# A change to a kernel

A Trainium2 kernel in raw Bass. Each change is traced through the code before it is run; then its result is given, and at the end why.

## The inputs

From the reference program:

~~~python
D_MODEL = 1024
BATCH = 1
SEQ = 1024
DEPTH = 2
N_HEADS = 8
HEAD_DIM = 64
ATT_WIDTH = N_HEADS * HEAD_DIM
POOL_GROUPS = 4
POOL_WIDTH = D_MODEL - ATT_WIDTH
POOL_GROUP_DIM = POOL_WIDTH // POOL_GROUPS
POOL_WINDOWS = (2, 4, 8, 16)
MIX_WIDTH = ATT_WIDTH + POOL_WIDTH
IN_WIDTH = 3 * ATT_WIDTH + POOL_WIDTH
DILATED_BRANCHES = ((128, 1), (512, 4), (2048, 16))
ROT_DIM = HEAD_DIM // 4
ROPE_THETA = 500000.0
N_EXPERT_GROUPS = 4
EXPERTS_PER_GROUP = 4
N_EXPERTS = N_EXPERT_GROUPS * EXPERTS_PER_GROUP
TOP_K_IN_GROUP = 2
D_EXPERT = D_MODEL // 4
RMS_EPS = 1e-6
NEG_INF = -1e30
kernel_name = "hybrid_dilated_attn_pool_hiermoe"
_drawn_inputs = setup_inputs
def setup_inputs(seed: int = 0) -> dict:
    key = jax.random.key(seed)
    ks = jax.random.split(key, 16)
    f32 = jnp.float32
    nrm = lambda k, shape: jax.random.normal(k, shape, dtype=f32)
    return {
        "x": nrm(ks[0], (BATCH, SEQ, D_MODEL)),
        "norm1_gain": 1.0 + 0.02 * nrm(ks[1], (DEPTH, D_MODEL)),
        "w_in": nrm(ks[2], (DEPTH, D_MODEL, IN_WIDTH)) * D_MODEL ** -0.5,
        "q_norm_gain": 1.0 + 0.02 * nrm(ks[3], (DEPTH, HEAD_DIM)),
        "k_norm_gain": 1.0 + 0.02 * nrm(ks[4], (DEPTH, HEAD_DIM)),
        "w_pool": nrm(ks[5], (DEPTH, POOL_GROUPS, POOL_GROUP_DIM, POOL_GROUP_DIM)) * POOL_GROUP_DIM ** -0.5,
        "pool_scale": 1.0 + 0.02 * nrm(ks[6], (DEPTH, POOL_WIDTH)),
        "w_out": nrm(ks[7], (DEPTH, MIX_WIDTH, D_MODEL)) * MIX_WIDTH ** -0.5,
        "norm2_gain": 1.0 + 0.02 * nrm(ks[8], (DEPTH, D_MODEL)),
        "w_group": nrm(ks[9], (DEPTH, D_MODEL, N_EXPERT_GROUPS)) * D_MODEL ** -0.5,
        "b_group": 0.01 * nrm(ks[10], (DEPTH, N_EXPERT_GROUPS)),
        "w_router": nrm(ks[11], (DEPTH, D_MODEL, N_EXPERTS)) * D_MODEL ** -0.5,
        "b_router": 0.01 * nrm(ks[12], (DEPTH, N_EXPERTS)),
        "w_gate": nrm(ks[13], (DEPTH, N_EXPERTS, D_MODEL, D_EXPERT)) * D_MODEL ** -0.5,
        "w_up": nrm(ks[14], (DEPTH, N_EXPERTS, D_MODEL, D_EXPERT)) * D_MODEL ** -0.5,
        "w_down": nrm(ks[15], (DEPTH, N_EXPERTS, D_EXPERT, D_MODEL)) * D_EXPERT ** -0.5,
    }
def setup_inputs(seed=0):
    import zlib
    import numpy as np
    out = dict(_drawn_inputs(seed))
    spreads = {}
    factors = {'q_norm_gain': 6.743, 'k_norm_gain': 8.0, 'b_group': 2.873, 'b_router': 4.261}
    for name, (base, spread) in spreads.items():
        noise = np.random.default_rng([zlib.crc32(name.encode()), seed]).standard_normal(out[name].shape)
        drawn = base * np.exp(spread * noise) if base else spread * noise
        out[name] = __import__('jax').numpy.asarray(drawn.astype(out[name].dtype))
    for name, factor in factors.items():
        out[name] = (out[name] * factor).astype(out[name].dtype)
    return out
~~~

## The kernel

This version passes the check below. Parts that the changes do not touch are left out, as marked.

~~~python
import math
from contextlib import ExitStack
import numpy as np
import concourse.bass as bass
from concourse import mybir
P = 128
DEPTH, SEQ, D = 2, 1024, 1024
HEADS, HD = 8, 64
ATT = HEADS * HD
NG, GD = 4, 128
POOL_WINDOWS = (2, 4, 8, 16)
BRANCHES = ((128, 1), (512, 4), (2048, 16))
ROT, THETA = HD // 4, 500000.0
EG, EPG = 4, 4
NE, FE = EG * EPG, 256
EPS = 1e-6
NEG = -1e30
T = SEQ // P
K = D // P
PAIRS = HEADS // 2
BLOCKS = (2 * SEQ - NE) // P + NE
ROWS = BLOCKS * P
# ... lines 23 to 26 left out
C_JJ = C_SIN + T * ROT
C_TOK = C_JJ + P
C_DESC = C_TOK + 2 * T
# ... lines 30 to 43 stand in the diff
    row = np.arange(P)[:, None]
    dist = (T - 1) * P + row - np.arange(SEQ)[None, :]
    count = np.zeros(dist.shape, np.int64)
# ... lines 47 to 53 left out
    ang = np.arange(SEQ, dtype=np.float32)[:, None] * inv_freq.astype(np.float32)[None, :]
    cos, sin = np.cos(ang).astype(np.float32), np.sin(ang).astype(np.float32)
    both = np.concatenate([cos, cos], 1), np.concatenate([-sin, sin], 1)
# ... lines 57 to 68 stand in the diff
    f16 = mybir.dt.float16
    f32, i32, bf16, f32r = mybir.dt.float32, mybir.dt.int32, mybir.dt.bfloat16, mybir.dt.float32r
    ALU, ACT, AX = mybir.AluOpType, mybir.ActivationFunctionType, mybir.AxisListType
    ds = bass.ds
    ctx = ExitStack()
    with ctx:
        def sb(name, shape, dt=f32):
            return ctx.enter_context(nc.sbuf_tensor(name, shape, dt))
        def sem(name):
# ... lines 78 to 84 stand in the diff
        AT_U = AT_V + T * ATT
        AT_K = AT_U + NG * (PAD + SEQ)
        AT_Q = AT_K + 4 * SEQ
        big_start = -(-nc.sbuf_base // 32) * 32
        big = sb("big", [P, AT_Q + 4 * SEQ])
# ... lines 90 to 98 left out
        A = sb("arena", [P, 8192])
        cst = sb("cst", [P, C_ALL])
        par_flat = sb("par_flat", [P, DEPTH * NPAR + K])
        par_all = par_flat[:, 0:DEPTH * NPAR].rearrange("p (l n) -> p l n", l=DEPTH)
        par = sb("par", [P, NPAR])
        wr_all = sb("wr_all", [P, DEPTH * K * NR + P])
# ... lines 105 to 113 stand in the diff
        qT = qT_r[:, :].rearrange("p (a s) -> p a s", a=PAIRS)
        kT = kT_r[:, :].rearrange("p (a s) -> p a s", a=PAIRS)
# ... lines 116 to 121 stand in the diff
        w_in_lo = [part(f"w_in_lo{i}", (2 * i + 1) * K * 512, K * 512) for i in range(2)]
        HALF_IN = K * 512 // 2
# ... lines 124 to 129 left out
        AT_E, E_GU, E_ALL = AT_V // 2, K * 2 * FE, K * 2 * FE + 2 * D
        assert AT_E + SLOTS * E_ALL <= AT_Q + 4 * SEQ
        w_gu = [big[:, AT_E + i * E_ALL:AT_E + i * E_ALL + E_GU].rearrange("p (k n) -> p k n", k=K)
# ... lines 133 to 139 stand in the diff
        xs = A[:, 0:D]
        sqz = A[:, 1024:1536].rearrange("p (h c) -> p h c", c=HD)
        rope = A[:, 1536:1792].rearrange("p (a h c) -> p a h c", a=2, h=HEADS)
# ... lines 143 to 152 left out
        prT = ring(3072, SEQ, inner=P)
        pr = ring(5120, SEQ)
        xs2 = ring(2048, D)
# ... lines 156 to 161 stand in the diff
        sg, act = A[:, 4096:4352], A[:, 4352:4608]
        aT = A[:, 4608:4864].rearrange("p (k n) -> p k n", n=P)
        y = ring(4864, D, RING)
# ... lines 165 to 168 left out
        x_ready = sem("x_ready")
        params = sem("params")
# ... lines 171 to 176 left out
        gain_in = sem("gain_in")
# ... lines 178 to 207 left out
        op_done = sem("op_done")
# ... lines 209 to 211 left out
        xt2_done = sem("xt2_done")
        h2T_ready = sem("h2T_ready")
        rt_done = sem("rt_done")
        logits = sem("logits")
        ge_ready = sem("ge_ready")
        ge_exp = sem("ge_exp")
        dm_ready = sem("dm_ready")
        dm_exp = sem("dm_exp")
        onehots = sem("onehots")
        ranks = sem("ranks")
        located = sem("located")
# ... lines 223 to 228 stand in the diff
        gu_done = sem("gu_done")
        silu_done = sem("silu_done")
        a_ready = sem("a_ready")
        a_t_done = sem("a_t_done")
        aT_ready = sem("aT_ready")
        dn_done = sem("dn_done")
        y0_ready = sem("y0_ready")
        y1_ready = sem("y1_ready")
        rows_t = sem("rows_t")
        rows_in = sem("rows_in")
# ... lines 239 to 256 stand in the diff
        class Chain:
            def __init__(self, eng, s):
                self.eng, self.s, self.n = eng, s, 0
            def link(self, ins):
                ins.then_inc(self.s, 1)
                self.n += 1
                self.eng.wait_ge(self.s, self.n)
            def restart(self):
                self.eng.sem_clear(self.s)
                self.n = 0
        def steps(eng, n, body, chain=None, ring=2, sure=0, maybe=None, begun=False):
            if not begun:
                body(0, 0, 0)
            loops = (n - 2) // ring
            for lo, hi in ((0, sure), (sure, loops)):
                if lo == hi:
                    continue
                if maybe and lo == sure:
                    body = maybe
                with eng.Fori(lo, hi) as j:
                    if chain:
                        chain.restart()
                    for i in range(1, ring + 1):
                        body(ring * j + i, i % ring, j + i // ring)
            if chain:
                chain.restart()
            for t in range(1 + ring * loops, n):
                body(t, t % ring, t // ring)
# ... lines 285 to 289 left out
        def first(t):
            return isinstance(t, int) and t == 0
        def last(t, n):
            return isinstance(t, int) and t == n - 1
        def spread(ap, n):
            return ap.unsqueeze(2).to_broadcast([ap.shape[0], ap.shape[1], n])
        places, at = {}, 6656
# ... lines 297 to 303 stand in the diff
        at = 0
        for name, n in (("tmp", 512), ("tmp2", 512), ("OH1", T * NE), ("OH2", T * NE), ("off", T * NE),
# ... lines 306 to 310 left out
        def R(name, inner=None):
            return places[name].rearrange("p (a b) -> p a b", b=inner) if inner else places[name]
# ... lines 313 to 315 left out
        def _(sp):
# ... lines 317 to 328 left out
            sp.wait_ge(s_ms, 2)
            with sp.Fori(0, DEPTH) as l:
                wout = w_out[ds(l, 1), :, :].rearrange("a (k p) n -> p (a k) n", p=P)
                sp.wait_ge(s_par, DEPTH * 4 * 16)
                used = sp.value_load(start_i[0:1, NE:NE + 1], min_val=2 * SEQ // P, max_val=BLOCKS)
                sp.wait_ge(dn_done, upto(l, BLOCKS, used - BLOCKS))
                load_in(l, 1, 2)
# ... lines 336 to 341 stand in the diff
                load_in(l, 3, 3)
                sp.wait_ge(z_done, upto(l, 4 * T, 4 * T - 1))
                for h in range(2):
                    sp.dma_start(w_o[h], wout[:, :, h * 512:(h + 1) * 512]).then_inc(s_wout[h], 16)
# ... lines 346 to 379 left out
        def _(pool):
# ... lines 381 to 390 left out
            for t in range(2, T):
                pool.dma_start(xr[:, t, :], x[0, t * P:(t + 1) * P, :]).then_inc(s_x[t], 16)
            for t in range(1, T):
                pool.wait_ge(s_x[t], 16)
                pool.sem_inc(x_ready, 1)
            pool.dma_start(cst[:, C_MASK:C_ID], consts[:, C_MASK:C_ID]).then_inc(s_mask, 16)
            pool.wait_ge(z_done, upto(0, 4 * T, 5))
            wr = wr_all[:, 0:DEPTH * K * NR].rearrange("p (l k n) -> p l k n", l=DEPTH, k=K)
            for l in range(DEPTH):
# ... lines 400 to 407 stand in the diff
                sA = W[:, 2, :, :].rearrange("p k n -> p (k n)")[:, 0:PAD + SEQ]
                sB = W[:, 2, :, :].rearrange("p k n -> p (k n)")[:, 1280:1280 + PAD + SEQ]
                pool.wait_ge(z_done, upto(l, 4 * T, 4 * T))
                pool.sem_inc(s_passed, 1)
# ... lines 412 to 414 left out
                def pool_group(g):
# ... lines 416 to 429 left out
                    ins = nc.gpsimd.tensor_tensor(out=u[:, PAD:], in0=src[:, PAD:], in1=u[:, PAD:],
# ... lines 431 to 449 left out
                pool.wait_ge(rows_known, upto(l, 1, 1))
                for i in range(2):
                    pool.wait_ge(s_tok[i], (l + 1) * (16 * (T // 2)) + 1)
                    pool.sem_inc(s_passed, 1)
                def load_rows(j, slot, m):
                    if not first(j):
                        pool.wait_ge(xtm_done, upto(l, BLOCKS, j - RING + 1))
                        pool.wait_ge(s_xg[slot], l * (16 * USES[slot]) + 16 * m)
                        pool.sem_inc(s_passed, 1)
                    ch.link(nc.gpsimd.tensor_copy(next_tok[:, slot:slot + 1], row_tok[:, ds(j, 1)]))
# ... lines 460 to 490 stand in the diff
                                   (b_router, BIAS_R + EG, NE)):
# ... lines 492 to 494 left out
            def square_x(l, t, par_):
                a_.wait_ge(x_ready, upto(l, T, t + 1))
# ... lines 497 to 520 left out
            with a_.Fori(0, DEPTH) as l:
# ... lines 522 to 540 left out
                def in_act(t, par_, h):
# ... lines 542 to 547 left out
                    if h == 0 and last(t, T):
                        in_high(l, 2)
# ... lines 550 to 557 stand in the diff
                    if h and last(t, T):
                        a_.wait_ge(xt_done, upto(l, 2 * T, 2 * T))
# ... lines 560 to 581 left out
                with a_.Fori(0, PAIRS) as p:
# ... lines 583 to 613 left out
                    for h in range(2):
                        a_.wait_ge(at_done, upto(l, 2 * PAIRS, p * 2 + h + 1))
                        sc.activation(attT[:, p, h * 512:(h + 1) * 512], ps[:, 4 + h, :], ACT.Copy).then_inc(at_ev, 1)
                ch.restart()
# ... lines 618 to 623 stand in the diff
                    sc.activation(cat_hi[par_][:, 0:4, :], attT[:, :, ds(t * P, P)], ACT.Copy)
                    sc.activation(cat_hi[par_][:, 4:8, :], poolT[:, :, ds(t * P, P)], ACT.Copy).then_inc(cat_top, 1)
# ... lines 626 to 629 left out
                def out_act(t, par_, m):
# ... lines 631 to 636 left out
                    sc.activation(st[:, 2 + par_:3 + par_], st[:, par_:par_ + 1], ACT.Sqrt,
                                      bias=eps, scale=1.0 / D).then_inc(sd2, 1)
# ... lines 639 to 641 left out
                sc.activation(R("ee"), R("ge"), ACT.Exp).then_inc(ge_exp, 1)
                a_.wait_ge(dm_ready, upto(l, 1, 1))
                sc.activation(R("e2"), R("dm"), ACT.Exp).then_inc(dm_exp, 1)
# ... lines 645 to 655 stand in the diff
                    if not first(t):
                        moe_down(t - 1, *before(slot, m))
                    a_.wait_ge(a_t_done, upto(l, BLOCKS, t + 1))
                    sc.activation(aT, ps[:, 3, 0:FE].rearrange("p (k c) -> p k c", c=P), ACT.Copy).then_inc(aT_ready, 1)
                def maybe_down(t, slot, m):
                    with a_.If(used > t):
                        a_.wait_ge(silu_done, upto(l, BLOCKS, t + 1))
                        a_.wait_ge(aT_ready, upto(l, BLOCKS, t + 1))
# ... lines 664 to 670 stand in the diff
                    with a_.Else():
                        maybe_down(t - 1, *before(slot, m))
                        a_.sem_inc(silu_done, 1)
                        a_.sem_inc(aT_ready, 1)
                a_.wait_ge(routed, upto(l, 1, 1))
                a_.sem_inc(s_passed, 1)
# ... lines 677 to 686 left out
        def _(dve):
            ve = nc.vector
# ... lines 689 to 695 stand in the diff
            def rsqrt(ss, sd, r, tmp, scale):
                ch.link(ve.tensor_scalar(tmp, ss, scale, EPS, ALU.mult, ALU.add))
# ... lines 698 to 702 left out
            def times_gain(dst, gain, banks, waited):
                for h in range(2):
                    ins = ve.tensor_tensor(out=dst[:, 4 * h:4 * h + 4, :],
# ... lines 706 to 708 left out
            def norm_x(l, t, par_):
                dve.wait_ge(sd1, upto(l, T, t + 1))
                r = st[:, 4 + par_:5 + par_]
                rsqrt(st[:, par_:par_ + 1], st[:, 2 + par_:3 + par_], r, st[:, 6:7], 1.0 / D)
                ve.tensor_copy(st[:, ds(128 + t, 1)], r)
                ve.tensor_scalar(xs, xr[:, t, :], r, None, ALU.mult).then_inc(xs_ready, 1)
# ... lines 715 to 719 left out
            def gain1(l, n, par_):
                dve.wait_ge(xt_done, upto(l, 2 * T, n + 1))
                hi, lo = hT_hi[par_], hT_lo[par_]
                for h in range(2):
                    ins = ve.tensor_tensor(out=hi[:, 4 * h:4 * h + 4, :],
                                           in0=ps[:, h, :].rearrange("p (a c) -> p a c", c=P),
                                           in1=spread(par[:, G1 + 4 * h:G1 + 4 * h + 4], P), op=ALU.mult)
                ch.link(ins)
                for k in range(K):
                    ins = ve.scalar_tensor_tensor(out=lo[:, k, :], in0=ps[:, k // 4, (k % 4) * P:(k % 4 + 1) * P],
                                                  scalar=par[:, G1 + k:G1 + k + 1], in1=hi[:, k, :].bitcast(f32),
                                                  op0=ALU.mult, op1=ALU.subtract)
                ins.then_inc(hT_ready, 1)
            def in_low(l, i):
                raw = raw_in[i].rearrange("p k n -> p (k n)")
                for g in range(2):
                    c = slice(g * HALF_IN, (g + 1) * HALF_IN)
                    dve.wait_ge(win_top, upto(l, 8, 2 * i + g + 1))
                    ve.tensor_tensor(out=w_in_lo[i % 2][:, c], in0=raw[:, c],
                                     in1=w_in_hi[i % 2][:, c].bitcast(f32), op=ALU.subtract).then_inc(win_split, 1)
# ... lines 740 to 756 left out
            def norm_qk(l, t, par_, h):
                n = h * T + t
                dve.wait_ge(sqz_done, upto(l, 2 * T, n + 1))
                ch.link(ve.tensor_reduce(st[:, 16:24], sqz, AX.X, ALU.add))
                ch.link(ve.tensor_scalar(st[:, 16:24], st[:, 16:24], 1.0 / HD, EPS, ALU.mult, ALU.add))
                dve.sem_inc(var_ready, 1)
                dve.wait_ge(sdz, upto(l, 2 * T, n + 1))
                r, tmp, var = st[:, 48:56], st[:, 96:104], st[:, 16:24]
                scale = HD ** -0.5 if h == 0 else 1.0
                ch.link(ve.reciprocal(r, st[:, 32:40]))
                ch.link(ve.tensor_tensor(out=tmp, in0=var, in1=r, op=ALU.mult))
                ch.link(ve.tensor_tensor(out=tmp, in0=tmp, in1=r, op=ALU.mult))
                ch.link(ve.tensor_scalar(tmp, tmp, -0.5 * scale, 1.5 * scale, ALU.mult, ALU.add))
                ch.link(ve.tensor_tensor(out=r, in0=tmp, in1=r, op=ALU.mult))
                z = zn[par_]
                if not first(t):
                    dve.wait_ge(tqk_done, upto(l, 3 * T, t - 1 if h == 0 else T + 2 * t - 3))
                elif h == 1:
                    dve.wait_ge(tqk_done, upto(l, 3 * T, T - 1))
                ve.tensor_tensor(out=z, in0=ps[:, 2 + 2 * par_, :].rearrange("p (h c) -> p h c", c=HD),
                                 in1=spread(r, HD), op=ALU.mult).then_inc(zqk_free, 1)
                dve.wait_ge(zqk_free, upto(l, 2 * T, n + 1))
                g = par[:, GQK + HD * h:GQK + HD * (h + 1)].unsqueeze(1).to_broadcast([P, HEADS, HD])
                ch.link(ve.tensor_tensor(out=z, in0=z, in1=g, op=ALU.mult))
                half = ROT // 2
                def table(at, lo, n):
                    return cst[:, ds(at + lo + t * ROT, n)].unsqueeze(1).to_broadcast([P, HEADS, n])
                ve.tensor_tensor(out=rope[:, 0, :, :], in0=z[:, :, 0:ROT], in1=table(C_COS, 0, ROT), op=ALU.mult)
                ve.tensor_tensor(out=rope[:, 1, :, 0:half], in0=z[:, :, half:ROT], in1=table(C_SIN, 0, half), op=ALU.mult)
                ch.link(ve.tensor_tensor(out=rope[:, 1, :, half:ROT], in0=z[:, :, 0:half],
                                         in1=table(C_SIN, half, half), op=ALU.mult))
                ve.tensor_tensor(out=z[:, :, 0:ROT], in0=rope[:, 0, :, :], in1=rope[:, 1, :, :], op=ALU.add).then_inc(qk_ready, 1)
# ... lines 789 to 797 left out
            with dve.Fori(0, DEPTH) as l:
# ... lines 799 to 866 left out
                def add_bias(t, par_):
                    dve.wait_ge(rt_done, upto(l, T, t + 1))
                    ve.tensor_tensor(out=R("lg", NR)[:, ds(t, 1), :],
                                         in0=ps[:, 6 + par_, 0:NR].unsqueeze(1),
                                         in1=par[:, BIAS_R:BIAS_R + NR].unsqueeze(1), op=ALU.add).then_inc(logits, 1)
                def gain2(t, par_):
                    dve.wait_ge(xt2_done, upto(l, T, t + 1))
                    times_gain(h2T[par_], par[:, G2:G2 + K], 4, h2T_ready)
                def cat_low(t, par_):
                    dve.wait_ge(cat_top, upto(l, T, t + 1))
                    for c, src in ((0, attT), (4, poolT)):
# ... lines 878 to 884 stand in the diff
                        cat_low(t + 1, 1 - par_)
                    if not first(t):
                        gain2(t - 1, 1 - par_)
                    dve.wait_ge(op_done, upto(l, T, t + 1))
                    ve.tensor_tensor(out=xr[:, t, :], in0=ps[:, 2 * par_:2 * par_ + 2, :].rearrange("p a c -> p (a c)"),
                                         in1=xr[:, t, :], op=ALU.add).then_inc(x_upd, 1)
# ... lines 891 to 904 left out
                def tt(out_, a, b, op):
                    ch.link(ve.tensor_tensor(out=out_, in0=a, in1=b, op=op))
# ... lines 907 to 931 left out
                ve.tensor_tensor(out=R("M"), in0=R("OH1"), in1=R("OH2"), op=ALU.add).then_inc(onehots, 1)
# ... lines 933 to 947 left out
                big = R("tmp")[:, 0:NE * T].rearrange("p (e t) -> p e t", t=T)
                tt(big, spread(R("cnt"), T), cst[:, C_THR:C_THR + T].unsqueeze(1).to_broadcast([P, NE, T]), ALU.is_gt)
                ch.link(ve.tensor_reduce(R("te"), big, AX.X, ALU.add))
                big = R("tmp")[:, 0:NE * NE].rearrange("p (e f) -> p e f", f=NE)
# ... lines 952 to 955 left out
                ch.link(ve.scalar_tensor_tensor(out=base, in0=R("start").unsqueeze(1).to_broadcast([P, T, NE]),
                                                scalar=float(P), in1=off, op0=ALU.mult, op1=ALU.add))
                ch.link(ve.tensor_tensor(out=R("base"), in0=ps[:, 0, 0:T * NE], in1=R("base"), op=ALU.add))
                for k, OH in enumerate(("OH1", "OH2")):
# ... lines 960 to 966 stand in the diff
                ch.link(ve.tensor_reduce(R("blk"), R("tmp", 32), AX.X, ALU.add))
                ch.link(ve.tensor_scalar(R("blk"), R("blk"), -1.0, None, ALU.add))
                tt(R("tmp2", 32), spread(R("blk"), 32), count, ALU.is_equal)
                tt(in_block, R("tmp2", 32), spread(cst[:, C_TOK:C_TOK + 2 * T], 32), ALU.mult)
                ch.link(ve.scalar_tensor_tensor(out=R("posf"), in0=R("blk"), scalar=-float(P), in1=R("posf"),
                                                op0=ALU.mult, op1=ALU.add))
                for k in range(2):
                    ve.tensor_tensor(out=in_row[:, k * T:(k + 1) * T, :], in0=spread(R("posf")[:, k * T:(k + 1) * T], P),
# ... lines 975 to 981 stand in the diff
                big = R("tmp3").rearrange("p (j e) -> p j e", e=NE)
                tt(big, cst[:, C_JJ:C_JJ + 32].unsqueeze(2).to_broadcast([P, 32, NE]),
                   R("start").unsqueeze(1).to_broadcast([P, 32, NE]), ALU.is_ge)
                ch.link(ve.tensor_reduce(R("bef"), big, AX.X, ALU.add))
# ... lines 986 to 1006 stand in the diff
                    with dve.If(used > t):
                        y_evac(t, slot, m)
                        dve.wait_ge(a_ready, upto(l, BLOCKS, t + 1))
                        if not last(t, BLOCKS):
                            dve.wait_ge(xgT_ready, upto(l, BLOCKS, t + 2))
                        dve.wait_ge(y0_ready, upto(l, BLOCKS, t + 1))
                        dve.sem_inc(s_passed, 1)
                    with dve.Else():
                        dve.sem_inc(y0_ready, 1)
                def maybe_dve(t, slot, m):
                    with dve.If(used > t):
                        moe_dve(t, slot, m)
                    with dve.Else():
                        maybe_evac(t - 1, *before(slot, m))
                        if not last(t, BLOCKS):
                            dve.sem_inc(xgT_ready, 1)
                        dve.sem_inc(a_ready, 1)
# ... lines 1024 to 1056 stand in the diff
            te.transpose(ps[:, 7, 0:DEPTH * GQK], par_rows, ident[0:DEPTH * GQK, 0:DEPTH * GQK]).then_inc(rows_t, 1)
            def transposes(bank, srcs):
                for i, src in enumerate(srcs):
                    ins = te.transpose(ps[:, bank + i // 4, (i % 4) * P:(i % 4 + 1) * P], src, ident)
# ... lines 1061 to 1063 left out
            with pe.Fori(0, DEPTH) as l:
# ... lines 1065 to 1067 left out
                def z(par_, i, split):
                    hi = w_in_hi[i].rearrange("p (k n) -> p k n", k=K)
                    lo = w_in_lo[i].rearrange("p (k n) -> p k n", k=K)
                    for k in range(K):
                        if split is not None and k % (K // 2) == 0:
                            pe.wait_ge(win_split, upto(l, 8, 2 * split + k // (K // 2) + 1))
                        for n, (a, b) in enumerate(((hT_hi, hi), (hT_hi, lo), (hT_lo, hi))):
                            ins = te.matmul(ps[:, 2 + 2 * par_ + i, :], a[par_][:, k, :], b[:, k, :],
# ... lines 1076 to 1222 left out
                for k in range(2):
                    pe.wait_ge(located, upto(l, 2, k + 1))
                    for c in range(k * T, (k + 1) * T):
                        ins = te.matmul(ps[:, 2, 0:32], in_row[:, c, :], in_block[:, c, :],
# ... lines 1227 to 1239 left out
                def gate_up(t):
                    at = weights(t)
                    for k in range(K):
                        ins = te.matmul(ps[:, 2, :], xgT[:, k, :], big[:, ds(at + k * 2 * FE, 2 * FE)],
                                        start=k == 0, stop=k == K - 1)
                    ins.then_inc(gu_done, 1)
                def down(t):
                    pe.wait_ge(aT_ready, upto(l, BLOCKS, t + 1))
                    if not first(t):
                        pe.wait_ge(y0_ready, upto(l, BLOCKS, t))
                        pe.wait_ge(y1_ready, upto(l, BLOCKS, t))
                    pe.sem_inc(s_passed, 1)
                    at = weights(t)
                    for h in range(2):
                        for k in range(2):
                            ins = te.matmul(ps[:, 4 + h, :], aT[:, k, :], big[:, ds(at + (E_GU + k * D + 512 * h), 512)],
# ... lines 1256 to 1261 stand in the diff
                    if not first(t):
                        pe.wait_ge(a_ready, upto(l, BLOCKS, t))
                    pe.sem_inc(s_passed, 1)
# ... lines 1265 to 1293 left out
def kernel(**inputs):
    import concourse.bacc as bacc
    from concourse.bass_utils import run_bass_kernel_spmd
    nc = bacc.Bacc("TRN2", target_bir_lowering=False, num_devices=1)
    arrays = {n: np.ascontiguousarray(inputs[n]) for n in _INS}
# ... lines 1299 to 1305 stand in the diff
~~~

## The check

Each version is built for the chip and then run in the instruction-level simulator with its race detector on. The run must end, and the outputs must be finite and agree with the reference within bounds. A version can fail by a data race, a semaphore race, a deadlock, NaN or inf, wrong values, a read of memory that it has not written, or a refusal by the build. The simulator fills memory that was never written with NaN and refuses most reads of bytes that still belong to an earlier tile. The race detector takes semaphore waits and drains, with what follows from them, as order. Queue order serves between TensorE's matmuls and transposes, except in the row-tile case below; on another engine it does not order a compute instruction's write after an earlier compute instruction's read, whatever the distance. It also counts as data races, when nothing orders them, two engines on one PSUM bank and 32-partition quadrant, reads included; two matmuls from different row tiles of one tiling mode into one bank and quadrant; and two Pool instructions in which different Q7 cores both read or both write the same 16 partitions, the cores being counted from each operand's start partition. A wait on an engine's compute instruction covers its earlier compute instructions. Most reads of SBUF or PSUM bytes last written under another tensor's name are refused, padding included.

## Change 1, to the kernel above

~~~diff
--- before.py
+++ after.py
@@ -30,14 +30,16 @@
 C_THR = C_DESC + 4
 C_LT = C_THR + T
 C_INV = C_LT + NE * NE
-C_ALL = C_INV + 16
+C_SPARE = C_INV + 16
+C_ALL = C_SPARE + 32
 G1, G2, PSC = 0, K, 2 * K
 GQK = 2 * K + NG
 BIAS_R = GQK + 2 * HD
 NPAR = BIAS_R + NR
 RING = 3
-GATHS = 4
 SLOTS = 4
+AHEAD = 5
+OUT_ROWS = SEQ + ROWS
 BIAS = BLOCKS
 def shape_constants():
     c = np.zeros((P, C_ALL), np.float32)
@@ -57,12 +59,13 @@
     for at, table in zip((C_COS, C_SIN), both):
         c[:, at:at + T * ROT] = table.reshape(T, P, ROT).transpose(1, 0, 2).reshape(P, T * ROT)
     c[:, C_JJ:C_JJ + P] = np.arange(P)
-    c[:, C_TOK:C_TOK + 2 * T] = np.tile(P * np.arange(T), 2)[None, :] + row
+    c[:, C_TOK:C_TOK + 2 * T] = np.tile(P * np.arange(T), 2)[None, :] + row + 1
     c[:, C_DESC:C_DESC + 4] = 4 - np.arange(4)
     c[:, C_THR:C_THR + T] = np.where(np.arange(T) > 0, P * np.arange(T), -1)
     e = np.arange(NE)
     c[:, C_LT:C_LT + NE * NE] = (e[None, :] < e[:, None]).reshape(-1)
     c[:, C_INV:C_INV + 16] = 1.0 / (1.0 + np.arange(16))
+    c[:, C_SPARE:C_SPARE + 32] = SEQ + 1 + P * np.minimum(np.arange(32), BLOCKS - 1)[None, :] + row
     return c
 def trunk(nc, x, norm1_gain, w_in, q_norm_gain, k_norm_gain, w_pool, pool_scale, w_out,
           norm2_gain, w_group, b_group, w_router, b_router, w_gate, w_up, w_down, consts, out):
@@ -78,7 +81,6 @@
             return ctx.enter_context(nc.semaphore(name))
         ctx.enter_context(nc.allow_non_contiguous_dma(reason="small parameters, once"))
         token_rows = nc.dram_tensor("token_rows", (SEQ, D), f32, kind="Internal").ap()
-        y_table = nc.dram_tensor("y_table", (ROWS, D), f32, kind="Internal").ap()
         xr = sb("x_res", [P, T, D])
         PAD = 16
         AT_V = 4 * K * 512
@@ -105,9 +107,9 @@
         wpool = sb("wpool", [P, NG, GD])
         st = sb("st", [P, 160])
         gate_w = sb("gate_w", [P, 2, T])
-        pos_i = sb("pos_i", [P, 2, T], i32)
         row_tok = sb("row_tok", [P, 32], i32)
         next_tok = sb("next_tok", [P, RING], i32)
+        next_dst = sb("next_dst", [P, RING], i32)
         block_e = sb("block_e", [P, 32], i32)
         start_i = sb("start_i", [P, NE + 1], i32)
         ps = ctx.enter_context(nc.psum_tensor("ps", [P, 8, 512], f32))
@@ -116,6 +118,10 @@
         attT, poolT = qT, kT
         v = v_r[:, :].rearrange("p (t c) -> p t c", t=T)
         u_flat = big[:, AT_U:AT_U + K * 512]
+        gate_bits = xr[:, 0, 0:6 * T].bitcast(i32).rearrange("p (k c) -> p k c", k=3)
+        list_bits = xr[:, 0, 64:160].bitcast(i32).rearrange("p (k b) -> p k b", k=3)
+        list_gate = xr[:, 0, 160:192]
+        row_dst = xr[:, 0, 192:224].bitcast(i32)
         raw_in = [W[:, 1, :, :], W[:, 3, :, :], kT_r.rearrange("p (k n) -> p k n", k=K),
                   u_flat.rearrange("p (k n) -> p k n", k=K)]
         w_in_hi = [part(f"w_in_hi{i}", 2 * i * K * 512, K * 512) for i in range(2)]
@@ -133,7 +139,6 @@
                 for i in range(SLOTS)]
         w_dn = [big[:, AT_E + i * E_ALL + E_GU:AT_E + (i + 1) * E_ALL].rearrange("p (k n) -> p k n", k=2)
                 for i in range(SLOTS)]
-        gath = [big[:, AT_K + 2 * D * i:AT_K + 2 * D * (i + 1)].rearrange("p (k n) -> p k n", k=2) for i in range(GATHS)]
         def ring(at, size, n=2, inner=None):
             r = [A[:, at + size * i:at + size * (i + 1)] for i in range(n)]
             return [a.rearrange("p (k n) -> p k n", n=inner) for a in r] if inner else r
@@ -156,6 +161,7 @@
         h2T = ring(4096, D, inner=P)
         in_row = A[:, 4096:5120].bitcast(f16).rearrange("p (c r) -> p c r", r=P)
         in_block = A[:, 5120:5376].bitcast(f16).rearrange("p (c b) -> p c b", b=32)
+        in_gate = A[:, 5376:6144].bitcast(f16).rearrange("p (c k b) -> p c k b", k=3, b=32)
         junk2 = A[:, 6144:6656].bitcast(bf16)
         xg = ring(0, D, RING)
         xgT = A[:, 3072:4096].rearrange("p (k n) -> p k n", n=P)
@@ -223,6 +229,9 @@
         listed = sem("listed")
         rows_known = sem("rows_known")
         routed = sem("routed")
+        gate_parts = sem("gate_parts")
+        gates_listed = sem("gates_listed")
+        y_whole = sem("y_whole")
         w_loaded = sem("w_loaded")
         xtm_done = sem("xtm_done")
         xgT_ready = sem("xgT_ready")
@@ -239,18 +248,18 @@
         s_passed = sem("s_passed")
         def upto(l, per_layer, n):
             return l * per_layer + n + BIAS
+        def upto_added(l, n):
+            return l * (16 * BLOCKS) + 16 * n
         s_cst, s_x, s_par = sem("s_cst"), [sem(f"s_x{t}") for t in range(T)], sem("s_par")
         s_rows, s_wr = sem("s_rows"), sem("s_wr")
         s_mask = sem("s_mask")
         s_win = [[sem(f"s_win{c}{g}") for g in range(2)] for c in range(4)]
         s_wout = [sem(f"s_wout{c}") for c in range(2)]
-        s_wpool, s_fill = sem("s_wpool"), sem("s_fill")
+        s_wpool = sem("s_wpool")
         s_tok = [sem(f"s_tok{i}") for i in range(2)]
         s_w = [sem(f"s_w{i}") for i in range(SLOTS)]
         s_xg = [sem(f"s_xg{i}") for i in range(RING)]
-        s_y = [sem(f"s_y{i}") for i in range(RING)]
-        s_gath = [sem(f"s_gath{i}") for i in range(GATHS)]
-        s_out = sem("s_out")
+        s_base, s_add = sem("s_base"), sem("s_add")
         s_ms = sem("s_ms")
         s_dve, s_act, s_pool = sem("s_dve"), sem("s_act"), sem("s_pool")
         USES = [(BLOCKS + RING - 1 - i) // RING for i in range(RING)]
@@ -297,7 +306,8 @@
         for name, n in (("lg", T * NR), ("ge", T * EG), ("ee", T * EG), ("gm", T), ("gs", T), ("pt", T),
                         ("is1", T * 4), ("sm", T), ("goh", T * EG), ("es", T * EPG), ("m1", T), ("oh1", T * 4),
                         ("es2", T * EPG), ("m2", T), ("oh2", T * 4), ("dm", T), ("e2", T), ("rd", T),
-                        ("te", NE), ("start", NE), ("cnt", NE), ("posf", 2 * T), ("blk", 2 * T), ("bef", 32), ("M", T * NE)):
+                        ("te", NE), ("start", NE), ("cnt", NE), ("posf", 2 * T), ("blk", 2 * T), ("bef", 32), ("M", T * NE),
+                        ("parts", 6 * T), ("spare", 32)):
             places[name] = A[:, at:at + n]
             at += n
         assert at <= 8192
@@ -336,6 +346,13 @@
                 sp.wait_ge(pm_done, upto(l, 2 * NG, 0))
                 sp.dma_start(wpool[:, :, :], w_pool[ds(l, 1), :, :, :].rearrange("a g c e -> c (a g) e"))\
                     .then_inc(s_wpool, 16)
+                with sp.If(l > 0):
+                    sp.wait_ge(s_add, upto_added(l, 0))
+                    for t in range(T):
+                        sp.dma_start(xr[:, t, :], out[t * P:(t + 1) * P, :]).then_inc(s_x[t], 16)
+                    for t in range(T):
+                        sp.wait_ge(s_x[t], l * 16 + 16)
+                        sp.sem_inc(x_ready, 1)
                 sp.wait_ge(rows_t, 1)
                 sp.wait_ge(x_ready, upto(l, T, T))
                 load_in(l, 2, 1)
@@ -400,8 +417,6 @@
                 for src, at, n in ((w_group, 0, EG), (w_router, EG, NE)):
                     pool.dma_start(wr[:, l, :, at:at + n], src[l, :, :].rearrange("(k p) n -> p k n", p=P))\
                         .then_inc(s_wr, 16)
-            for j in range(2 * SEQ // P, BLOCKS):
-                pool.dma_start(y_table[j * P:(j + 1) * P, :], xr[:, 0, :]).then_inc(s_fill, 16)
             with pool.Fori(0, DEPTH) as l:
                 ch.restart()
                 pool.wait_ge(t_evac, upto(l, 3 * T, 3 * T))
@@ -460,31 +475,42 @@
                     pool.indirect_dma_start(
                         out=xg[slot], out_offset=None, in_=token_rows,
                         in_offset=bass.IndirectOffsetOnAxis(ap=next_tok[:, slot:slot + 1], axis=0)).then_inc(s_xg[slot], 16)
+                def add_rows(j, slot):
+                    pool.wait_ge(y_whole, upto(l, BLOCKS, j + 1))
+                    pool.sem_inc(s_passed, 1)
+                    ch.link(nc.gpsimd.tensor_copy(next_dst[:, slot:slot + 1], row_dst[:, ds(j, 1)]))
+                    pool.indirect_dma_start(
+                        out=out, out_offset=bass.IndirectOffsetOnAxis(ap=next_dst[:, slot:slot + 1], axis=0),
+                        in_=y[slot], in_offset=None, compute_op=ALU.add).then_inc(s_add, 16)
+                def move_rows(j, slot, m):
+                    load_rows(j, slot, m)
+                    if not isinstance(j, int) or j >= AHEAD:
+                        add_rows(j - AHEAD, (slot - AHEAD) % RING)
                 ch.restart()
-                steps(pool, BLOCKS, load_rows, ch, ring=RING)
-                for i in range(RING):
-                    pool.wait_ge(s_y[i], (l + 1) * (16 * USES[i]) + 1)
-                    pool.sem_inc(s_passed, 1)
-                for t in range(T):
-                    if t >= GATHS:
-                        pool.wait_ge(x_ready, upto(l + 1, T, t - GATHS + 1))
+                for j in range(AHEAD + 1):
+                    move_rows(j, j % RING, j // RING)
+                    if j == 0:
+                        pool.wait_ge(s_base, (l + 1) * (16 * T))
                         pool.sem_inc(s_passed, 1)
-                    for k in range(2):
-                        pool.indirect_dma_start(
-                            out=gath[t % GATHS][:, k, :], out_offset=None,
-                            in_=y_table, in_offset=bass.IndirectOffsetOnAxis(ap=pos_i[:, k, t:t + 1], axis=0),
-                        ).then_inc(s_gath[t % GATHS], 16)
-            for t in range(T):
-                pool.wait_ge(x_ready, upto(DEPTH, T, t + 1))
-                pool.dma_start(out[0, t * P:(t + 1) * P, :], xr[:, t, :]).then_inc(s_out, 16)
-            pool.wait_ge(s_out, 16 * T)
+                n_loops = (BLOCKS - AHEAD - 1) // RING
+                with pool.Fori(0, n_loops) as i:
+                    ch.restart()
+                    for k in range(RING):
+                        j = AHEAD + 1 + k
+                        move_rows(RING * i + j, j % RING, i + j // RING)
+                ch.restart()
+                for j in range(AHEAD + 1 + RING * n_loops, BLOCKS):
+                    move_rows(j, j % RING, j // RING)
+                for j in range(BLOCKS - AHEAD, BLOCKS):
+                    add_rows(j, j % RING)
+            pool.wait_ge(s_add, upto_added(DEPTH, 0))
         @block.scalar
         def _(a_):
             sc = nc.scalar
             for s in (params, q_high_in, k_high_in, win_top, gain_in, sd1, sqz_done, sdz, cat_top, v_copied, u_copied, t_evac, p_ready, pt0_ev, at_ev, sd2,
-                      ge_exp, dm_exp, silu_done, aT_ready, y1_ready):
+                      ge_exp, dm_exp, silu_done, aT_ready, y1_ready, y_whole):
                 a_.sem_inc(s, BIAS)
-            for s in s_y + s_tok:
+            for s in s_tok:
                 a_.sem_inc(s, 1)
             for l in range(DEPTH):
                 for src, at, n in ((q_norm_gain, GQK, HD), (k_norm_gain, GQK + HD, HD), (b_group, BIAS_R, EG),
@@ -550,8 +576,6 @@
                     a_.wait_ge(var_ready, upto(l, 2 * T, n + 1))
                     sc.activation(st[:, 32:40], st[:, 16:24], ACT.Sqrt).then_inc(sdz, 1)
                     if not first(t):
-                        if h == 0:
-                            a_.wait_ge(x_ready, upto(l, T, T))
                         evac_turned(h, t - 1, h)
                         if h:
                             evac_turned(h, t - 1, 2)
@@ -618,6 +642,7 @@
                 def store_tokens(t, par_):
                     a_.wait_ge(xs2_ready, upto(l, T, t + 1))
                     a_.dma_start(token_rows[ds(t * P, P), :], xs2[par_]).then_inc(s_tok[par_], 16)
+                    a_.dma_start(out[ds(t * P, P), :], xr[:, t, :]).then_inc(s_base, 16)
                 def cat_high(t, par_):
                     if not first(t):
                         a_.wait_ge(op_done, upto(l, T, t - 1))
@@ -645,11 +670,13 @@
                 in_high(l + 1, 0)
                 def moe_down(t, slot, m):
                     a_.wait_ge(dn_done, upto(l, BLOCKS, t + 1))
-                    a_.wait_ge(s_y[slot], l * (16 * USES[slot]) + 16 * m + 1)
+                    a_.wait_ge(y_whole, upto(l, BLOCKS, t + 2 - RING))
                     sc.activation(y[slot][:, 512:1024], ps[:, 5, :], ACT.Copy).then_inc(y1_ready, 1)
                     a_.wait_ge(y0_ready, upto(l, BLOCKS, t + 1))
                     a_.wait_ge(y1_ready, upto(l, BLOCKS, t + 1))
-                    a_.dma_start(y_table[ds(t * P, P), :], y[slot]).then_inc(s_y[slot], 16)
+                    if not first(t):
+                        a_.wait_ge(s_add, upto_added(l, t))
+                    a_.sem_inc(y_whole, 1)
                 def moe_act(t, slot, m):
                     a_.wait_ge(gu_done, upto(l, BLOCKS, t + 1))
                     sc.activation(sg, ps[:, 2, 0:FE], ACT.Silu).then_inc(silu_done, 1)
@@ -664,7 +691,7 @@
                         moe_down(t, slot, m)
                     with a_.Else():
                         a_.sem_inc(y1_ready, 1)
-                        a_.sem_inc(s_y[slot], 16)
+                        a_.sem_inc(y_whole, 1)
                 def maybe_act(t, slot, m):
                     with a_.If(used > t):
                         moe_act(t, slot, m)
@@ -689,7 +716,7 @@
             ch = Chain(dve, s_dve)
             for s in (staged, win_split, xs_ready, hT_ready, var_ready, zqk_free, qk_ready, sm_ready, pt1_ev, o_ev,
                       poolT_ready, cat_ready, x_upd, xs2_ready, h2T_ready, logits, ge_ready, dm_ready, onehots, located, rows_known, routed,
-                      xgT_ready, a_ready, y0_ready):
+                      xgT_ready, a_ready, y0_ready, gate_parts):
                 dve.sem_inc(s, BIAS)
             ch.link(ve.memset(wr_all[:, DEPTH * K * NR:], 0.0))
             dve.wait_ge(s_cst, 16)
@@ -878,7 +905,6 @@
                         ins = ve.tensor_tensor(out=cat_lo[par_][:, c:c + 4, :], in0=src[:, :, ds(t * P, P)],
                                                in1=cat_hi[par_][:, c:c + 4, :].bitcast(f32), op=ALU.subtract)
                     ins.then_inc(cat_ready, 1)
-                dve.wait_ge(s_fill, 16 * (BLOCKS - 2 * SEQ // P))
                 cat_low(0, 0)
                 def out_dve(t, par_, m):
                     if not last(t, T):
@@ -960,7 +986,6 @@
                     tt(R("tmp")[:, 0:T * NE], R(OH), R("base"), ALU.mult)
                     ch.link(ve.tensor_reduce(R("posf")[:, k * T:(k + 1) * T],
                                              R("tmp")[:, 0:T * NE].rearrange("p (t e) -> p t e", e=NE), AX.X, ALU.add))
-                ch.link(ve.tensor_copy(pos_i[:, :, :].rearrange("p k t -> p (k t)"), R("posf")))
                 count = cst[:, C_JJ:C_JJ + 32].unsqueeze(1).to_broadcast([P, 2 * T, 32])
                 ch.link(ve.tensor_scalar(R("blk"), R("posf"), 1.0 / P, None, ALU.mult))
                 tt(R("tmp", 32), spread(R("blk"), 32), count, ALU.is_ge)
@@ -975,7 +1000,7 @@
                                      in1=cst[:, C_JJ:C_JJ + P].unsqueeze(1).to_broadcast([P, T, P]),
                                      op=ALU.is_equal).then_inc(located, 1)
                 dve.wait_ge(listed, upto(l, 1, 1))
-                ve.tensor_copy(row_tok[:, :], ps[:, 2, 0:32]).then_inc(rows_known, 1)
+                ve.tensor_scalar(row_tok[:, :], ps[:, 2, 0:32], -1.0, 0.0, ALU.add, ALU.max).then_inc(rows_known, 1)
                 ch.link(ve.tensor_copy(start_i[:, 0:NE], R("start")))
                 ch.link(ve.tensor_tensor(out=start_i[:, NE:NE + 1], in0=R("start")[:, NE - 1:NE],
                                          in1=R("te")[:, NE - 1:NE], op=ALU.add))
@@ -986,21 +1011,45 @@
                 ve.tensor_scalar(block_e[:, :], R("bef"), -1.0, None, ALU.add).then_inc(routed, 1)
                 dve.wait_ge(routed, upto(l, 1, 1))
                 dve.sem_inc(s_passed, 1)
+                dve.wait_ge(s_base, (l + 1) * (16 * T))
+                dve.sem_inc(s_passed, 1)
+                bits = gate_w[:, :, :].rearrange("p k t -> p (k t)").bitcast(i32)
+                ve.tensor_scalar(gate_bits[:, 0, :], bits, 0x7FF, None, ALU.bitwise_and)
+                ve.tensor_scalar(gate_bits[:, 1, :], bits, 11, 0x7FF, ALU.logical_shift_right, ALU.bitwise_and)
+                ch.link(ve.tensor_scalar(gate_bits[:, 2, :], bits, 22, None, ALU.logical_shift_right))
+                ch.link(ve.tensor_copy(R("parts"), gate_bits[:, :, :].rearrange("p k c -> p (k c)")))
+                parts = R("parts").rearrange("p (k c) -> p k c", k=3)
+                tt(R("tmp3", 32), spread(R("blk"), 32), count, ALU.is_equal)
+                for k in range(3):
+                    ins = ve.tensor_tensor(out=in_gate[:, :, k, :], in0=R("tmp3", 32), in1=spread(parts[:, k, :], 32),
+                                           op=ALU.mult)
+                ins.then_inc(gate_parts, 1)
+                ch.link(ve.tensor_scalar(R("spare"), ps[:, 2, 0:32], 0.0, None, ALU.is_equal))
+                tt(R("spare"), R("spare"), cst[:, C_SPARE:C_SPARE + 32], ALU.mult)
+                ch.link(ve.scalar_tensor_tensor(out=row_dst[:, :], in0=ps[:, 2, 0:32], scalar=-1.0, in1=R("spare"),
+                                                op0=ALU.add, op1=ALU.add))
                 used = dve.value_load(start_i[0:1, NE:NE + 1], min_val=2 * SEQ // P, max_val=BLOCKS)
                 def rows_evac(t):
                     dve.wait_ge(xtm_done, upto(l, BLOCKS, t + 1))
                     times_gain(xgT, par[:, G2:G2 + K], 0, xgT_ready)
                 def y_evac(t, slot, m):
                     dve.wait_ge(dn_done, upto(l, BLOCKS, t + 1))
-                    dve.wait_ge(s_y[slot], l * (16 * USES[slot]) + 16 * m + 1)
+                    dve.wait_ge(y_whole, upto(l, BLOCKS, t + 2 - RING))
                     ve.tensor_copy(y[slot][:, 0:512], ps[:, 4, :]).then_inc(y0_ready, 1)
                 in_low(l + 1, 0)
                 rows_evac(0)
+                dve.wait_ge(gates_listed, upto(l, 1, 1))
+                ch.link(ve.tensor_copy(list_bits[:, :, :].rearrange("p k b -> p (k b)"), ps[:, 7, 0:96]))
+                ch.link(ve.scalar_tensor_tensor(out=list_bits[:, 1, :], in0=list_bits[:, 2, :], scalar=11,
+                                                in1=list_bits[:, 1, :], op0=ALU.logical_shift_left, op1=ALU.bitwise_or))
+                ch.link(ve.scalar_tensor_tensor(out=list_gate[:, :].bitcast(i32), in0=list_bits[:, 1, :], scalar=11,
+                                                in1=list_bits[:, 0, :], op0=ALU.logical_shift_left, op1=ALU.bitwise_or))
                 def moe_dve(t, slot, m):
                     if not last(t, BLOCKS):
                         rows_evac(t + 1)
                     dve.wait_ge(silu_done, upto(l, BLOCKS, t + 1))
-                    ve.tensor_tensor(out=act, in0=ps[:, 2, FE:2 * FE], in1=sg, op=ALU.mult).then_inc(a_ready, 1)
+                    ve.scalar_tensor_tensor(out=act, in0=ps[:, 2, FE:2 * FE], scalar=list_gate[:, ds(t, 1)], in1=sg,
+                                            op0=ALU.mult, op1=ALU.mult).then_inc(a_ready, 1)
                     if not first(t):
                         y_evac(t - 1, *before(slot, m))
                 def maybe_evac(t, slot, m):
@@ -1024,33 +1073,21 @@
                 steps(dve, BLOCKS, moe_dve, ring=RING, sure=SURE, maybe=maybe_dve)
                 maybe_evac(BLOCKS - 1, (BLOCKS - 1) % RING, (BLOCKS - 1) // RING)
                 ch.restart()
-                for t in range(T):
-                    b = t % GATHS
-                    dve.wait_ge(s_gath[b], l * (16 * 2 * (T // GATHS)) + 32 * (t // GATHS + 1))
-                    ch.link(ve.scalar_tensor_tensor(out=xr[:, t, :], in0=gath[b][:, 0, :], scalar=gate_w[:, 0, t:t + 1],
-                                                    in1=xr[:, t, :], op0=ALU.mult, op1=ALU.add))
-                    ve.scalar_tensor_tensor(out=xr[:, t, :], in0=gath[b][:, 1, :], scalar=gate_w[:, 1, t:t + 1],
-                                                in1=xr[:, t, :], op0=ALU.mult, op1=ALU.add).then_inc(x_ready, 1)
-                    if t in (0, 1, 3, 5):
-                        with dve.If(l < DEPTH - 1):
-                            if t == 0:
-                                norm_x(l + 1, 0, 0)
-                                dve.wait_ge(gain_in, upto(l + 1, 1, 1))
-                                gain1(l + 1, 0, 0)
-                                in_low(l + 1, 1)
-                            if t == 1:
-                                norm_x(l + 1, 1, 1)
-                            if t == 3:
-                                gain1(l + 1, 1, 1)
-                            if t == 5:
-                                dve.wait_ge(params, upto(l + 1, 1, 1))
-                                norm_qk(l + 1, 0, 0, 0)
-                        ch.restart()
+                with dve.If(l < DEPTH - 1):
+                    norm_x(l + 1, 0, 0)
+                    dve.wait_ge(gain_in, upto(l + 1, 1, 1))
+                    gain1(l + 1, 0, 0)
+                    in_low(l + 1, 1)
+                    norm_x(l + 1, 1, 1)
+                    gain1(l + 1, 1, 1)
+                    dve.wait_ge(params, upto(l + 1, 1, 1))
+                    norm_qk(l + 1, 0, 0, 0)
+                ch.restart()
         @block.tensor
         def _(pe):
             te = nc.tensor
             for s in (xt_done, z_done, tqk_done, s_done, pt0_done, pt1_done, pv_done, at_done, pm_done,
-                      op_done, xt2_done, rt_done, ranks, listed, xtm_done, gu_done, a_t_done, dn_done):
+                      op_done, xt2_done, rt_done, ranks, listed, gates_listed, xtm_done, gu_done, a_t_done, dn_done):
                 pe.sem_inc(s, BIAS)
             pe.wait_ge(s_cst, 16)
             pe.wait_ge(s_rows, 3 * 16)
@@ -1256,6 +1293,11 @@
                                             start=k == 0, stop=k == 1)
                     ins.then_inc(dn_done, 1)
                 xtm(0, 0, 0)
+                pe.wait_ge(gate_parts, upto(l, 1, 1))
+                for c in range(2 * T):
+                    ins = te.matmul(ps[:, 7, 0:96], in_row[:, c, :], in_gate[:, c, :, :].rearrange("p k b -> p (k b)"),
+                                    start=c == 0, stop=c == 2 * T - 1)
+                ins.then_inc(gates_listed, 1)
                 used = pe.value_load(start_i[0:1, NE:NE + 1], min_val=2 * SEQ // P, max_val=BLOCKS)
                 def moe_pe(t, slot, m):
                     pe.wait_ge(xgT_ready, upto(l, BLOCKS, t + 1))
@@ -1299,7 +1341,7 @@
     arrays["consts"] = shape_constants()
     args = [nc.dram_tensor(f"in_{n}", a.shape, mybir.dt.from_np(a.dtype), kind="ExternalInput").ap()
             for n, a in arrays.items()]
-    args.append(nc.dram_tensor("out_x", (1, SEQ, D), mybir.dt.float32, kind="ExternalOutput").ap())
+    args.append(nc.dram_tensor("out_x", (OUT_ROWS, D), mybir.dt.float32, kind="ExternalOutput").ap())
     trunk(nc, *args)
     r = run_bass_kernel_spmd(nc, [{f"in_{n}": a for n, a in arrays.items()}], core_ids=[0])
-    return r.results[0]["out_x"]
+    return r.results[0]["out_x"][:SEQ].reshape(1, SEQ, D)
~~~

### Trace

1. The hunks in order.
- Constants: adds `C_SPARE` (32 columns), `AHEAD = 5` and `OUT_ROWS`; drops `GATHS`. `C_TOK` is now token + 1.
- Buffers: drops `y_table`, `pos_i` and `gath`. Adds `next_dst`, and overlays `gate_bits`, `list_bits`, `list_gate`, `row_dst` on `xr[:, 0, 0:224]`, and `in_gate` on `A[:, 5376:6144]`.
- Semaphores: adds `gate_parts`, `gates_listed`, `y_whole`, `s_base`, `s_add`; drops `s_y`, `s_gath`, `s_out`, `s_fill`.
- `parts` and `spare` join the places from 6656.
- SP reloads `xr` from `out` when `l > 0`.
- Pool scatters with an add into `out` in place of gathers.
- ACT stores the base, signals `y_whole`, and loses one `x_ready` wait.
- DVE builds gate bits and row destinations, scales `act`, and loses the final combine.
- PE lists gates into bank 7. The output gets 4992 rows and is sliced.

2. Sizes. BLOCKS = 2032//128 + 16 = 31, so ROWS = 3968 and OUT_ROWS = 4992. The largest spare row is 1024 + 30·128 + 127 = 4991, inside. Column 31 repeats column 30 but is never used as a block. The places list, with T = 8 and NR = 20, sums to 808 words, ending at 7464, below 8192. `in_gate` holds 16·3·32 = 1536 f16 values = 768 words, exactly 5376 to 6144.

3. Do the numbers survive f16? Token + 1 is at most 1024 and each gate part at most 2047, both exact in f16. One row of one block gets one contribution, so the sums are exact. Parts are cut at bits 0, 11 and 22, and rebuilt as `((k2 << 11) | k1) << 11 | k0`, which is the original word. An empty row has listing 0: `row_tok` becomes max(-1, 0) = 0, its gate is 0, and `row_dst` is -1 + SEQ + 1 + 128·j + r, a distinct spare row. Thus destinations inside one DMA are unique, which the Trainium skill's DMA page requires of an accumulating scatter.

4. Is `xr[:, 0]` free for scratch? DVE first does `dve.wait_ge(s_base, (l + 1) * (16 * T))`, the full count of eight stores, so the base has left. ACT's norm reads precede `sd2`, on which DVE has waited. Reload by SP follows `s_add` at l·496, all adds of the earlier layer; each add followed its Pool copy of `row_dst` and, for used blocks, the `act` that read `list_gate`. Ordered.

5. Bank 2 and `in_row`. The `row_dst` reads of `ps[:, 2, 0:32]` precede `rows_evac(0)` on DVE and are linked; `gate_up(0)` needs `xgT_ready`, so it comes later. The new gate matmuls read `in_row` and `in_gate` after `xtm(0)` and before `gate_up(0)`; `sg`, `act`, `aT` and `y` overwrite those bytes only after `gu_done` or what follows it, and a wait on a PE instruction covers its earlier ones. `in_gate` itself replaces `h2T`, whose PE readers are covered by `rt_done`. Bank 7 was last read by `add_bias`, before `onehots`. Closed by those waits.

6. `tmp3` is rewritten after `rows_known`, when gathers may already fill `A[:, 0:3072]`. Its place is in left-out lines; the kept code already writes it at that point, with 512 words, the same size as 16·32. `blk` lies above 6656. No printed conflict.

7. Do the `y` slots recycle safely? Both writers wait `y_whole` at t + 2 - 3 = t - 1 signals, so block t-2 has signalled. That signal followed `s_add` at 16·(t-2), so adds 0 to t-3 are done, and t-3 was the last user of this slot. For t = 5: four signals, block 3 waited on three adds, add 2 read slot 2, now free. Counts are unambiguous, since add t cannot start before signal t+1, so all 16·t increments come from adds 0 to t-1.

8. Can Pool stall that chain? `moe_down(t - 1)` inside `moe_act(t)` waits for add t-2, issued after load t+3, which waits `xtm_done` for t+1 blocks. Block t was transposed before `gate_up(t)`, whose `gu_done` ACT has passed. For t = 2: add 0 follows load 5, needing three blocks. No cycle.

9. Pool's loop: the prologue takes j = 0 to 5 with add 0; eight trips take 6 to 29 with adds 1 to 24; the tail takes 30 with add 25, then adds 26 to 30. At j = 6 the add slot is (0-5)%3 = 1, matching block 1. All 31 adds run, so 496 per layer, and the final wait is 992.

10. Unused blocks: `maybe_down`'s `Else` does `a_.sem_inc(y_whole, 1)` without an `s_add` wait, so tail adds overlap. Do they share bytes of `out`? An unused block has only spare rows of its own block, disjoint from every other block's. The last used block's token rows meet no later add. Stale `y` is only read, and next-layer writers come after `s_add`. By actual rows there is no conflict; a detector that took the whole of `out` for each scatter would see one.

11. `next_dst[slot]` is rewritten three adds later. For used blocks step 7 orders it. For tail blocks the older add may be in flight. The Trainium skill's DMA page has GpSimd cores generate descriptors for indirect DMAs, so the offsets are read by the Pool instruction; two intervening `ch.link` waits on later Pool copies cover it. If the read were charged to the transfer itself, it would be unordered.

12. The spare rows of `out` are accumulated without a first store. The final slice `[:SEQ]` drops them, and the reload reads only rows below SEQ. Whether the add's read of them is charged, no printed line settles. The earlier code filled the `y_table` blocks that can stay unused.

13. Layer change. SP increments `x_ready` eight times after waiting each `s_x[t]` at 32; `square_x`, `norm_x` and `load_in(l, 2, 1)` hang on those. The removed ACT wait on `x_ready` guarded the gathers in `qT`, now gone; `square_x` still waits on `x_ready`, which SP raises only after `s_add`. DVE's tail keeps its former sequence, and `load_in(l, 1, 2)` stands before the reload, so `in_low(l + 1, 1)` is not blocked.

14. Weighing: arithmetic, slot recycling and progress close. The riskiest access is the overlapped tail scatter-add into `out`, closed by the distinct `C_SPARE` rows. Remaining doubt is a race on `out` or `next_dst` in the tail, then the unwritten spare rows. A pass is forecast with moderate confidence.

Verdict before the run: it passes the check (chance of passing: 60 in 100).

### Result

The version failed with a data race.

~~~text
RaceCondition: Single-core race (core 0)
WRITE(next_dst) without proper synchronization with prior op READ(next_dst) that updates s_add to 352, but this WRITE only waited on s_add >= 336.
Prior Instruction I-775 :  PL DMACopy out=[dt.float32@out_x_set:[[1024, 4992], [1, 1024]]] in=[dt.float32@arena_set+4864:[[8192, 128], [1, 1024]], dt.int32@next_dst_set:[[3, 128], [1, 1]], R[Pool_last_index_773]] queue=qPoolDynamic mode=Copy oob_is_err=True cce_op=AluOpType.add single_packet=False ant_dge_precooked=False  update:S[s_add]+=16
Current Instruction I-765 :  PL TensorCopy out=[dt.int32@next_dst_set:[[3, 128], [1, 1]]] in=[dt.int32@x_res_set:R[Pool_tmp_770][[8192, 128], [1, 1]]]  update:S[s_pool]++1
~~~

## Trying a fix

Step 11's last sentence names this fault: the transfer reads `next_dst`. Add 21 raises `s_add` to 352; add 24 rewrites slot 0 knowing only 336, block 21's ACT wait. The repair must order every earlier add before the copy; awaiting only add j-3 could count increments from later adds.

~~~diff
--- before.py
+++ after.py
@@ -478,4 +478,5 @@
                 def add_rows(j, slot):
                     pool.wait_ge(y_whole, upto(l, BLOCKS, j + 1))
+                    pool.wait_ge(s_add, upto_added(l, j))
                     pool.sem_inc(s_passed, 1)
                     ch.link(nc.gpsimd.tensor_copy(next_dst[:, slot:slot + 1], row_dst[:, ds(j, 1)]))
~~~

Before add j exactly j adds of the layer have been issued, so `upto_added(l, j)` is met only when all have landed; add j's increments come after the wait. Pool awaits only its own issued transfers, so no cycle arises. The tail's accesses to `out` become ordered too. Remaining risks are a fault later in the layer change, hidden so far, or a check on the never-stored spare rows; both weigh less than the closed race. Chance of passing: 80 in 100.

The patched version stopped with an error in the simulator.

~~~text
RuntimeError: Attempt to update semaphore #176 s_x1 but it's being used by a software dma
~~~

### A second try, on top of the first

The `next_dst` race is no longer reported; the run now stops at another fault of the change, in the reload. The message refuses an update of `s_x1` because a software DMA uses that semaphore. GpSimd loads `xr` from `x` by software DMA under `s_x[t]`: the printed loop does so for t from 2, and a left-out line likely for t = 1. The change's SP line in `sp.If(l > 0)` adds hardware DMAs under the same `s_x[t]`. Index 0, likely loaded otherwise, passed; indices 2 to 7 would fail alike. The reload needs a semaphore that only SP's DMAs raise. One suffices if awaited at its full count, l · 128, before any `x_ready` increment. `s_add` is raised by GpSimd's DMAs alone and `s_base` by ACT's, so neither repeats the slip.

~~~diff
--- before.py
+++ after.py
@@ -260,5 +260,5 @@
         s_w = [sem(f"s_w{i}") for i in range(SLOTS)]
         s_xg = [sem(f"s_xg{i}") for i in range(RING)]
-        s_base, s_add = sem("s_base"), sem("s_add")
+        s_base, s_add, s_back = sem("s_base"), sem("s_add"), sem("s_back")
         s_ms = sem("s_ms")
         s_dve, s_act, s_pool = sem("s_dve"), sem("s_act"), sem("s_pool")
@@ -350,7 +350,7 @@
                     sp.wait_ge(s_add, upto_added(l, 0))
                     for t in range(T):
-                        sp.dma_start(xr[:, t, :], out[t * P:(t + 1) * P, :]).then_inc(s_x[t], 16)
+                        sp.dma_start(xr[:, t, :], out[t * P:(t + 1) * P, :]).then_inc(s_back, 16)
+                    sp.wait_ge(s_back, l * (16 * T))
                     for t in range(T):
-                        sp.wait_ge(s_x[t], l * 16 + 16)
                         sp.sem_inc(x_ready, 1)
                 sp.wait_ge(rows_t, 1)
~~~

With DEPTH = 2 the reload runs once, at l = 1; eight transfers raise `s_back` to exactly 128, so the wait admits no partial landing, and eight `x_ready` increments remain. The change had dropped more semaphores than it added, so one more fits. SP has already passed the layer's adds. The remaining risk is a fault in the second layer or at the final output, which neither run has reached; a pass is likelier than not. Chance of passing: 80 in 100.

The patched version passed the check.

The pass confirms both mends together: the first alone took the run past the race to the refusal in the reload, the second was not run alone, and no chip ran them. Both remove the reported fault, with more order than needed: tail adds no longer overlap, and no `x_ready` rises before the whole reload. ACT's `Else` could hold the `s_add` wait instead, with the same order (untested). The first try's "must order every earlier add" holds for a wait on the one shared `s_add` before each copy; a semaphore for each slot would need only add j-3 (untested). The second try guessed the left-out lines that load `xr` under `s_x[0]` and `s_x1`. Its "which neither run has reached" is wrong for the second layer: that run stopped in its reload.

## Why change 1 failed

Two rules decide the case, each from a message. This check counts an indirect DMA as reading its offsets until its completion increment. The simulator refuses a hardware DMA's update of a semaphore that a software DMA uses; here, by the diff, the update came from SP's hardware DMA.

Before the change, the gathers from `y_table` read `pos_i` in place, with no ring to reuse, and no later reload shared `s_x[t]`.

Whether a chip is harmed by the early rewrite is unclear. The Trainium skill's DMA page has Q7 cores compute the descriptors. The refusal of `s_x1` is the simulator's; no run here shows what a chip does with it.

The trace in hindsight. Step 11 reached the exact place: "For tail blocks the older add may be in flight." It then closed the question by assuming that the offsets are consumed by the Pool instruction. Its last sentence stated the opposite reading, and step 14 ranked that as remaining doubt instead of deciding it.

The printed code offered a test. For every block but block 0, `load_rows` waits on `s_xg[slot]` before it rewrites `next_tok[:, slot:slot + 1]`. `add_rows` had no such wait on `s_add`. The links cover only the copies; the DMA's one increment is on `s_add`.

Step 13 counted `s_x[t]` correctly but did not ask which queues raise it: Pool's loads in the first layer (printed for t from 2), SP's reload in the second.

Step 12 raised the unwritten spare rows. The patched version still adds into them without a first store and passes, so that does not fail this check. The patched version orders Step 10's overlapped adds; the distinct rows do hold by the code.

To carry over. When a change stages an indirect DMA's offsets in a buffer that is rewritten, look for an order from that DMA's full completion to each rewrite, for instance by a direct wait or through another engine's signal, on every branch, including the one for unused blocks that signals without waiting. When it reuses a DMA semaphore, check which kind of queue already raises it, as well as the count.
